# Causal masking inside the stick-breaking attention: from a per-tile GpSimd select to a precomputed bound applied on VectorE

A Trainium2 kernel in Tile, reviewed for correctness before it was run.

## The reference

~~~python
import jax, jax.numpy as jnp
from jax import lax
import numpy as np
D_MODEL = 2048
BATCH = 1
SEQ = 256
DEPTH = 2
CHUNK = 64
N_EVEN = (DEPTH + 1) // 2
N_ODD = DEPTH // 2
D_A = D_MODEL // 2
A_HEADS = 8
A_HEAD_DIM = D_A // A_HEADS
CONV_W = 4
LRU_C = 8.0
D_B = D_MODEL // 2
B_GROUPS = 8
B_GROUP_DIM = D_B // B_GROUPS
B_BLOCK = 128
C_HEADS = 8
C_HEAD_DIM = (D_MODEL // 2) // C_HEADS
D_C = C_HEADS * C_HEAD_DIM
SB_QBLOCK = 128
D_D = D_MODEL // 2
POOL_WINDOWS = (2, 4, 8, 16)
D_GROUPS = len(POOL_WINDOWS)
D_GROUP_DIM = D_D // D_GROUPS
D_FF = -(-8 * D_MODEL // (3 * 256)) * 256
ALPHA = (2 * DEPTH) ** 0.25
BETA = (8 * DEPTH) ** -0.25
EPS = 1e-5
kernel_name = "hybrid_rglru_gmlp_stickbreak_pool_deepnorm"
def layer_norm(x, g, b):
    xf = x.astype(jnp.float32)
    mu = xf.mean(-1, keepdims=True)
    var = jnp.square(xf - mu).mean(-1, keepdims=True)
    return ((xf - mu) * lax.rsqrt(var + EPS) * g + b).astype(x.dtype)
def adaln_terms(c, w, b):
    m = jax.nn.silu(c) @ w + b
    return jnp.split(m[:, None, :], 6, axis=-1)
def causal_dwconv(x, w, b):
    k, ch = w.shape
    y = lax.conv_general_dilated(x, w[:, None, :], window_strides=(1,), padding=((k - 1, 0),),
                                 dimension_numbers=('NWC', 'WIO', 'NWC'), feature_group_count=ch)
    return y + b
def rg_lru(x, w_r, b_r, w_i, b_i, lam):
    bsz, s, _ = x.shape
    xh = x.reshape(bsz, s, A_HEADS, A_HEAD_DIM)
    r = jax.nn.sigmoid(jnp.einsum('bshd,hde->bshe', xh, w_r) + b_r).reshape(bsz, s, D_A)
    i = jax.nn.sigmoid(jnp.einsum('bshd,hde->bshe', xh, w_i) + b_i).reshape(bsz, s, D_A)
    log_a = LRU_C * r.astype(jnp.float32) * jax.nn.log_sigmoid(lam.astype(jnp.float32))
    a = jnp.exp(log_a)
    u = jnp.sqrt(-jnp.expm1(2.0 * log_a)) * (i * x).astype(jnp.float32)
    def combine(lhs, rhs):
        a1, b1 = lhs
        a2, b2 = rhs
        return a1 * a2, a2 * b1 + b2
    _, h = lax.associative_scan(combine, (a, u), axis=1)
    return h.astype(x.dtype)
def chunk_spatial_gate(u, v, ln_g, ln_b, w_s, b_s):
    bsz, s, _ = v.shape
    v = layer_norm(v, ln_g, ln_b)
    vb = v.reshape(bsz, s // B_BLOCK, B_BLOCK, B_GROUPS, B_GROUP_DIM)
    pos = jnp.arange(B_BLOCK) // CHUNK
    mask = pos[None, :] <= pos[:, None]
    w = jnp.where(mask, w_s, 0.0)
    sv = jnp.einsum('gts,bnsgd->bntgd', w, vb) + b_s.T[:, :, None]
    return u * sv.reshape(bsz, s, D_B)
def stick_breaking_attention(q, k, v):
    s = q.shape[2]
    scale = C_HEAD_DIM ** -0.5
    outs = []
    for blk in range(s // SB_QBLOCK):
        q0 = blk * SB_QBLOCK
        q1 = q0 + SB_QBLOCK
        z = jnp.einsum('bhtd,bhsd->bhts', q[:, :, q0:q1], k[:, :, :q1]).astype(jnp.float32) * scale
        causal = jnp.arange(q1)[None, :] < jnp.arange(q0, q1)[:, None]
        log_1m = jnp.where(causal, jax.nn.log_sigmoid(-z), 0.0)
        between = lax.cumsum(log_1m, axis=3, reverse=True) - log_1m
        weight = jnp.where(causal, jnp.exp(jax.nn.log_sigmoid(z) + between), 0.0)
        outs.append(jnp.einsum('bhts,bhsd->bhtd', weight.astype(v.dtype), v[:, :, :q1]))
    return jnp.concatenate(outs, axis=2)
def multiscale_pool(x, w_g, scale):
    bsz, s, _ = x.shape
    xg = x.reshape(bsz, s, D_GROUPS, D_GROUP_DIM).astype(jnp.float32)
    cs = jnp.concatenate([jnp.zeros_like(xg[:, :1]), jnp.cumsum(xg, axis=1)], axis=1)
    t = jnp.arange(s)[:, None]
    win = jnp.array(POOL_WINDOWS)[None, :]
    lo = jnp.maximum(t + 1 - win, 0)
    cnt = jnp.minimum(t + 1, win).astype(jnp.float32)
    window_sum = cs[:, 1:] - cs[:, lo, jnp.arange(D_GROUPS)[None, :]]
    p = window_sum / cnt[None, :, :, None] - xg
    y = jnp.einsum('bsgd,gde->bsge', p.astype(x.dtype), w_g)
    return y.reshape(bsz, s, D_D) * scale
def mixer_ab(h, w_in, conv_w, conv_b, w_r, b_r, w_i, b_i, lam, vn_g, vn_b, w_s, b_s, w_out):
    z = h @ w_in
    xa, ga, ub, vb = jnp.split(z, [D_A, 2 * D_A, 2 * D_A + D_B], axis=-1)
    ya = rg_lru(causal_dwconv(xa, conv_w, conv_b), w_r, b_r, w_i, b_i, lam) * jax.nn.gelu(ga)
    yb = chunk_spatial_gate(jax.nn.gelu(ub), jax.nn.gelu(vb), vn_g, vn_b, w_s, b_s)
    return jnp.concatenate([ya, yb], axis=-1) @ w_out
def mixer_cd(h, w_in, w_pool, pool_scale, w_out):
    bsz, s, _ = h.shape
    z = h @ w_in
    q, k, v, p = jnp.split(z, [D_C, 2 * D_C, 3 * D_C], axis=-1)
    heads = lambda t: t.reshape(bsz, s, C_HEADS, C_HEAD_DIM).transpose(0, 2, 1, 3)
    yc = stick_breaking_attention(heads(q), heads(k), heads(v)).transpose(0, 2, 1, 3).reshape(bsz, s, D_C)
    yd = multiscale_pool(p, w_pool, pool_scale)
    return jnp.concatenate([yc, yd], axis=-1) @ w_out
def swiglu(h, w_gate, w_up, w_down):
    return (jax.nn.silu(h @ w_gate) * (h @ w_up)) @ w_down
def setup_inputs(seed: int = 0) -> dict:
    key = jax.random.key(seed)
    ks = jax.random.split(key, 32)
    nrm = lambda k, shape, s: jax.random.normal(k, shape, jnp.float32) * s
    d = D_MODEL
    a0 = jax.random.uniform(ks[12], (N_EVEN, D_A), jnp.float32, 0.9, 0.999)
    sig = a0 ** (1.0 / LRU_C)
    cd_w_in = nrm(ks[20], (N_ODD, d, 3 * D_C + D_D), d ** -0.5)
    cd_w_in = cd_w_in.at[:, :, 2 * D_C:3 * D_C].multiply(BETA)
    return {
        "x": nrm(ks[0], (BATCH, SEQ, d), 1.0),
        "c": nrm(ks[1], (BATCH, d), 1.0),
        "ada_w": nrm(ks[2], (DEPTH, d, 6 * d), 0.5 * d ** -0.5),
        "ada_b": nrm(ks[3], (DEPTH, 6 * d), 0.01),
        "norm_g": 1.0 + nrm(ks[4], (DEPTH, 2, d), 0.01),
        "norm_b": nrm(ks[5], (DEPTH, 2, d), 0.01),
        "ffn_w_gate": nrm(ks[6], (DEPTH, d, D_FF), d ** -0.5),
        "ffn_w_up": nrm(ks[7], (DEPTH, d, D_FF), BETA * d ** -0.5),
        "ffn_w_down": nrm(ks[8], (DEPTH, D_FF, d), BETA * D_FF ** -0.5),
        "ab_w_in": nrm(ks[9], (N_EVEN, d, 2 * D_A + 2 * D_B), d ** -0.5),
        "ab_conv_w": nrm(ks[10], (N_EVEN, CONV_W, D_A), CONV_W ** -0.5),
        "ab_conv_b": nrm(ks[11], (N_EVEN, D_A), 0.01),
        "ab_w_r": nrm(ks[13], (N_EVEN, A_HEADS, A_HEAD_DIM, A_HEAD_DIM), A_HEAD_DIM ** -0.5),
        "ab_b_r": nrm(ks[14], (N_EVEN, A_HEADS, A_HEAD_DIM), 0.01),
        "ab_w_i": nrm(ks[15], (N_EVEN, A_HEADS, A_HEAD_DIM, A_HEAD_DIM), A_HEAD_DIM ** -0.5),
        "ab_b_i": nrm(ks[16], (N_EVEN, A_HEADS, A_HEAD_DIM), 0.01),
        "ab_lambda": jnp.log(sig) - jnp.log1p(-sig),
        "ab_vnorm_g": 1.0 + nrm(ks[17], (N_EVEN, D_B), 0.01),
        "ab_vnorm_b": nrm(ks[18], (N_EVEN, D_B), 0.01),
        "ab_w_s": nrm(ks[19], (N_EVEN, B_GROUPS, B_BLOCK, B_BLOCK), 0.5 * B_BLOCK ** -0.5),
        "ab_b_s": 1.0 + nrm(ks[21], (N_EVEN, B_GROUPS, B_BLOCK), 0.01),
        "ab_w_out": nrm(ks[22], (N_EVEN, D_A + D_B, d), BETA * (D_A + D_B) ** -0.5),
        "cd_w_in": cd_w_in,
        "cd_w_pool": nrm(ks[23], (N_ODD, D_GROUPS, D_GROUP_DIM, D_GROUP_DIM), D_GROUP_DIM ** -0.5),
        "cd_pool_scale": 1.0 + nrm(ks[24], (N_ODD, D_D), 0.01),
        "cd_w_out": nrm(ks[25], (N_ODD, D_C + D_D, d), BETA * (D_C + D_D) ** -0.5),
    }
def reference(x, c, ada_w, ada_b, norm_g, norm_b, ffn_w_gate, ffn_w_up, ffn_w_down,
              ab_w_in, ab_conv_w, ab_conv_b, ab_w_r, ab_b_r, ab_w_i, ab_b_i, ab_lambda,
              ab_vnorm_g, ab_vnorm_b, ab_w_s, ab_b_s, ab_w_out,
              cd_w_in, cd_w_pool, cd_pool_scale, cd_w_out):
    for layer in range(DEPTH):
        shift1, scale1, gate1, shift2, scale2, gate2 = adaln_terms(c, ada_w[layer], ada_b[layer])
        j = layer // 2
        h = x * (1.0 + scale1) + shift1
        if layer % 2 == 0:
            out = mixer_ab(h, ab_w_in[j], ab_conv_w[j], ab_conv_b[j], ab_w_r[j], ab_b_r[j],
                           ab_w_i[j], ab_b_i[j], ab_lambda[j], ab_vnorm_g[j], ab_vnorm_b[j],
                           ab_w_s[j], ab_b_s[j], ab_w_out[j])
        else:
            out = mixer_cd(h, cd_w_in[j], cd_w_pool[j], cd_pool_scale[j], cd_w_out[j])
        x = layer_norm(ALPHA * x + (1.0 + gate1) * out, norm_g[layer, 0], norm_b[layer, 0])
        h = x * (1.0 + scale2) + shift2
        ffn_out = swiglu(h, ffn_w_gate[layer], ffn_w_up[layer], ffn_w_down[layer])
        x = layer_norm(ALPHA * x + (1.0 + gate2) * ffn_out, norm_g[layer, 1], norm_b[layer, 1])
    return x
_first_inputs = setup_inputs
def setup_inputs(seed=0):
    import zlib
    import numpy as np
    out = dict(_first_inputs(seed))
    spreads = {}
    factors = {'ada_b': 5.539,
     'norm_g': 2.821,
     'norm_b': 2.784,
     'ab_conv_b': 8.0,
     'ab_b_r': 8.0,
     'ab_b_i': 8.0,
     'ab_vnorm_g': 8.0,
     'ab_vnorm_b': 8.0,
     'ab_b_s': 8.0,
     'cd_pool_scale': 8.0}
    for name, (base, spread) in spreads.items():
        noise = np.random.default_rng([zlib.crc32(name.encode()), seed]).standard_normal(out[name].shape)
        drawn = base * np.exp(spread * noise) if base else spread * noise
        out[name] = __import__('jax').numpy.asarray(drawn.astype(out[name].dtype))
    for name, factor in factors.items():
        out[name] = (out[name] * factor).astype(out[name].dtype)
    return out
_narrow_inputs = setup_inputs
def setup_inputs(seed=0):
    out = dict(_narrow_inputs(seed))
    wider = {'norm_b': 3.68,
     'ab_w_r': 3.37,
     'ab_b_r': 12.0,
     'ab_b_i': 12.0,
     'ab_vnorm_g': 12.0,
     'ab_vnorm_b': 12.0,
     'ab_b_s': 6.82,
     'cd_pool_scale': 6.97}
    for name, times in wider.items():
        mean = out[name].mean()
        out[name] = (mean + times * (out[name] - mean)).astype(out[name].dtype)
    return out
_drawn_inputs = setup_inputs
def setup_inputs(seed=0):
    import zlib
    import numpy as np
    out = dict(_drawn_inputs(seed))
    spreads = {}
    factors = {'ab_b_r': 4.806}
    for name, (base, spread) in spreads.items():
        noise = np.random.default_rng([zlib.crc32(name.encode()), seed]).standard_normal(out[name].shape)
        drawn = base * np.exp(spread * noise) if base else spread * noise
        out[name] = __import__('jax').numpy.asarray(drawn.astype(out[name].dtype))
    for name, factor in factors.items():
        out[name] = (out[name] * factor).astype(out[name].dtype)
    return out
~~~

## The kernel before

This version passed the check below.

Parts that the change does not touch are left out, as marked.

~~~python
from contextlib import ExitStack, nullcontext
import concourse.bass as bass
import concourse.tile as tile
from concourse import bass_utils, mybir
from concourse._compat import with_exitstack
F32 = mybir.dt.float32
F32R = mybir.dt.float32r
AF = mybir.ActivationFunctionType
ALU = mybir.AluOpType
PSUM = bass.MemoryType.PSUM
P = 128
S = 256
D = 2048
KB = D // P
CH = 4
NB = 512
FF = 5632
NPAN = FF // NB
HEADS = 8
ALPHA = 4.0 ** 0.25
EPS = 1e-5
QSCALE = 128.0 ** -0.5
WINDOWS = (2, 4, 8, 16)
RATE_E = 1.0
RAW_GA = (0, 1)
RAW_OUT = (0, 1)
PAD = 16
FOLD = 2
BY_DMA = ('t3', 't4')
_VEC = {}
# ... lines 31 to 35 left out
NVEC = _off
@with_exitstack
def trunk_kernel(ctx, tc, I, out):
    nc = tc.nc
    V, A, G, T = nc.vector, nc.scalar, nc.gpsimd, nc.tensor
    def pool(name, bufs, **kw):
        return ctx.enter_context(tc.tile_pool(name=name, bufs=bufs, **kw))
# ... lines 43 to 51 left out
    silc = const.tile([P, D], F32, name="silc")
    nc.sync.dma_start(silc[0:1, :], I["c"])
    vec = const.tile([P, NVEC], F32, name="vec")
    nc.sync.dma_start(vec, I["vec"])
    ident = const.tile([P, P], F32, name="ident")
    negu = const.tile([P, P], F32, name="negu")
    ones = const.tile([P, P], F32, name="ones")
    G.memset(ones, 1.0)
    nones = const.tile([P, P], F32, name="nones")
    G.memset(nones, -1.0)
    mhalf = const.tile([P, 1], F32, name="mhalf")
    G.memset(mhalf, -0.5)
    half = const.tile([P, 1], F32, name="half")
# ... lines 65 to 71 left out
    def split(src, hp, lp, shape, hname, lname):
        h = hp.tile(shape, F32R, name=hname)
        l = lp.tile(shape, F32R, name=lname)
# ... lines 75 to 78 left out
    for l in range(2):
        for s in range(2):
            for nm in ("sc", "sh", "gt"):
                mods[l, s, nm] = const.tile([P, KB], F32, name=f"m{l}{s}{nm}")
    def ada_dot(acc, l, idx, kb):
        w = p_raw.tile([P, D], F32, name="w")
# ... lines 85 to 90 left out
    def ada_final(acc, l, s, nm, idx, k0, n):
# ... lines 92 to 99 left out
        if nm == "sh" and ln >= 0:
            sc = mods[l, s, "sc"][:, k0:k0 + n]
            t4 = p_t.tile([P, n], F32, name="t4")
# ... lines 103 to 105 left out
    def ada_tiles(l, s, part, q, n=CH):
        for nm, idx in (("sc", 3 * s + 1), ("sh", 3 * s)) if part == "s" else (("gt", 3 * s + 2),):
            acc = p_t.tile([P, n, 2], F32, name="ga")
# ... lines 109 to 123 left out
    def load_raw(src):
        w = p_raw.tile([P, 4, NB], F32, name="w")
        nc.sync.dma_start(w, src)
        return w
    def room_in(*names):
        def get(i):
            pl, name = names[i]
            return pl.tile([P, 2, NB], F32R, name=name)
# ... lines 132 to 171 left out
    def acc_bank():
        return psum["acc"].tile([P, NB], F32, name="acc")
# ... lines 174 to 226 left out
    def transposed(src, n):
        pt = psum["aux"].tile([P, n, P], F32, name="aux")
# ... lines 229 to 231 left out
    def rows(l, s):
        rg = p_row.tile([P, D], F32, name="rg")
        nc.sync.dma_start(rg, I["norm_g"][l, s:s + 1, :].partition_broadcast(P))
        rb = p_row.tile([P, D], F32, name="rb")
# ... lines 236 to 238 left out
    def gate_rows(l, s):
        gb = p_row.tile([P, D], F32, name="gb")
        pt = psum["aux"].tile([KB, P], F32, name="aux")
        T.transpose(pt, mods[l, s, "gt"], ident)
        g16 = p_t.tile([KB, P], F32, name="g16")
        A.activation(g16, pt, AF.Copy)
        if l == 0 and s == 0:
            for c in range(4):
                pt = psum["aux"].tile([P, CH, P], F32, name="aux")
# ... lines 248 to 253 left out
        gd = p_d.tile([1, D], F32, name="gd")
# ... lines 255 to 257 left out
    def make_resid(x, key, stats):
        def evac(nb, tb, bk, between=None, now=False):
            cs = slice(nb * NB, nb * NB + NB)
            e = p_t.tile([P, NB], F32, name="t512")
# ... lines 262 to 279 left out
    def norm_stats(stats):
        mv = p_t.tile([P, 2], F32, name="mv")
        V.bn_aggr(mv, stats)
        rs = p_t.tile([P, 1], F32, name="rs")
# ... lines 284 to 286 left out
    ENGINES = {nc.vector.engine, nc.scalar.engine, nc.tensor.engine}
    def normalize(l, s, x, stats, group2, src2, once, now=range(4)):
# ... lines 289 to 307 left out
        def chunk(tb, c):
            hx = p_t.tile([P, CH, P], F32, name="t512")
            affine(hx, tb, c)
            halves(hx, tb, c)
        def close(group, finish_, banks, evac, early):
            n0, n1 = group
            with tc.manual_schedule(engines=ENGINES):
# ... lines 315 to 325 left out
                r["xs"] = [(p_xs.tile([P, CH, S], F32R, name="xh"), p_xs.tile([P, CH, S], F32R, name="xl"))
# ... lines 327 to 329 left out
                hx = p_t.tile([P, CH, S], F32, name="hx0", bufs=1)
# ... lines 331 to 386 left out
    def fold_tokens(pool_, xs, room):
        sx = [pool_.tile([P, 3, CH, P], F32R, name=n) for n in ("sxh", "sxl")]
# ... lines 389 to 406 left out
    def folded(src, pans, xs, tokens, emit):
# ... lines 408 to 416 left out
        def t512(name="t512"):
            return p_t.tile([P, NB], F32, name=name)
        def transient():
            return psum["aux"].tile([P, NB], F32, name="aux")
# ... lines 421 to 425 left out
        for pan in pans:
            g, u = 2 * pan, 2 * pan + 1
            b11 = load_raw(src(g, 0))
            b12 = p_row.tile([P, 4, NB], F32, name="rg")
# ... lines 430 to 443 left out
            t = p_row.tile([P, 4, NB], F32, name="rb")
# ... lines 445 to 478 left out
    def ffn(l, ln, resid, x, pump, passes, finish):
        xs = ln["xs"]
        with tc.tile_pool(name=f"hid{l}", bufs=1) as p_hid:
            hid = [p_hid.tile([P, CH, S], F32, name=f"hid{c}") for c in range(NPAN)]
# ... lines 483 to 485 left out
            def evac_gu(nb, tb, bk, part=None):
                pan, up = divmod(nb, 2)
                if not up:
                    sg = p_t.tile([P, NB], F32, name=f"sg{tb}")
# ... lines 490 to 508 left out
            if passes is not None:
# ... lines 510 to 519 left out
                for ch in range(4):
                    linear(groups, (ch,), src, lambda gi, c: xs[c], (stash, add, add, final)[ch],
                           pump=passes[ch] if ch < 3 else pump, opened=ln["banks"] if ch == 0 else None, hold=ln["hold"] if ch == 0 else None)
                    if ch < 3:
                        drain_all(passes[ch])
            p1 = FOLD if l else NPAN
            parts = {gi: range(4 * gi // min(4, p1 - p0), 4 * (gi + 1) // min(4, p1 - p0)) for gi in range(min(4, p1 - p0))}
            def after(gi):
                for part in parts.get(gi, ()):
# ... lines 529 to 531 left out
            tokens = []
            linear([(2 * p, 2 * p + 1) for p in range(p0, p1)], range(4), src, lambda gi, ch: xs[ch], evac_gu,
                   after=after, pump=pump if l == 0 else None, opened=ln["banks"] if p0 == 0 else None,
                   hold=ln["hold"] if p0 == 0 else None)
            if p1 < NPAN:
                folded(src, range(p1, NPAN), xs, tokens, emit)
            rg, rb = rows(l, 1)
            if l == 0:
# ... lines 540 to 542 left out
            stats = [p_t.tile([P, 4, 6], F32, name=f"st{tb}") for tb in range(2)]
            res, close = finish(stats, rg, rb)
            linear([(0, 1), (2, 3)], range(NPAN), lambda nb, ch: I["wd"][l, nb, ch],
                   lambda gi, ch: xs_split(hid[slot(ch)]), make_resid(x, (l, 1), stats),
                   pump=pump, close=close, spare=room_in(*((p_hid, f"hid{i}") for i in range(8))))
        return res
    def out_proj(l, y, x, w, pump, room, now=range(4)):
        late_rows = []
        if l:
            gate_rows(l, 0)
        stats = [p_t.tile([P, 4, 6], F32, name=f"st{tb}") for tb in range(2)]
        ys = {}
        def stat(gi, ch):
            if ch not in ys:
                ys[ch] = xs_split(y[ch])
            return ys[ch]
        nxt = ffn_src(l)
        ln = normalize(l, 0, x, stats, (0, 1), nxt, l == 0, now)
        linear([(0, 1), (2, 3)], (2, 3, 0, 1), lambda nb, ch: w[nb, ch], stat, make_resid(x, (l, 0), stats), pump=pump,
               close=ln["close"], spare=room_in(*room) if room else None,
               raw=lambda gi, ci, nb: y[(2, 3, 0, 1)[ci]] if l == 0 and gi == 0 and 2 * ci + nb in RAW_OUT else None)
        def resid(part):
            if part == 0:
                late_rows.extend(rows(l, 0))
            residual(x, *late_rows, part)
        return ln, resid
    def lru_rate():
        n = HEADS
        lam = vc("lam", 0, n)
        w = const.tile([P, 7, n], F32, name="lru")
        ab, gs, s1, s2, pl, rate, decay = (w[:, i] for i in range(7))
        V.scalar_tensor_tensor(ab, lam, -1.0, lam, op0=ALU.mult, op1=ALU.max)
        A.activation(gs, ab, AF.Sigmoid, scale=-1.0)
        V.tensor_scalar(s1, gs, -1.0, 2.0, op0=ALU.mult, op1=ALU.add)
        V.reciprocal(s1, s1)
        V.tensor_tensor(s1, s1, gs, op=ALU.mult)
        V.tensor_tensor(s2, s1, s1, op=ALU.mult)
        V.tensor_scalar(pl, s2, 1.0 / 17, None, op0=ALU.mult)
        for k in (15, 13, 11, 9, 7, 5, 3):
            V.scalar_tensor_tensor(pl, pl, 1.0 / k, s2, op0=ALU.add, op1=ALU.mult)
        V.scalar_tensor_tensor(pl, pl, 1.0, s1, op0=ALU.add, op1=ALU.mult)
        V.tensor_scalar(ab, lam, -1.0, 0.0, op0=ALU.mult, op1=ALU.max)
        V.tensor_scalar(pl, pl, 8.0, None, op0=ALU.mult)
        V.scalar_tensor_tensor(rate, ab, 4.0, pl, op0=ALU.mult, op1=ALU.add)
        V.tensor_scalar(decay, rate, -2.0, None, op0=ALU.mult)
        return rate, decay
    def mixer_ab(pump):
        with ExitStack() as st:
            p1 = st.enter_context(tc.tile_pool(name="ab1", bufs=1))
            y = [p1.tile([P, CH, S], F32, name=f"y{c}") for c in range(4)]
            scr = p_res.tile([P, 2, D], F32, name="x")
            vg = scr[:, 0].rearrange("p (a b) -> p a b", a=2)
            wri = scr[:, 1].rearrange("p (g h e) -> p g h e", g=2, h=HEADS)
            wst = p1.tile([P, HEADS, P], F32, name="wst")
            rg = p_row.tile([P, 1024], F32, name="rg")
            rb = p_row.tile([P, 1024], F32, name="rb")
            ug = p1.tile([P, 2, 1024], F32, name="ug")
            vst = [p_t.tile([P, 2, 6], F32, name=f"vs{tb}") for tb in range(2)]
            xat, xs = {}, []
            src = lambda nb, ch: I["w_ab"][nb, ch]
            xa_sb = [y[j].rearrange("p (t a) b -> p t (a b)", t=2) for j in range(2)]
            dst = {7: vg[:, :, NB:], 4: ug[:, :, 0:NB], 5: ug[:, :, NB:]}
            with tc.tile_pool(name="pshead", bufs=1, space=PSUM) as p8, tc.tile_pool(name="hraw", bufs=3) as p_hr:
                head = [(nb, tb) for nb in (0, 1, 6) for tb in range(2)]
                banks = {k: p8.tile([P, NB], F32, name=f"hd{k[0]}{k[1]}") for k in head}
                def stream(nb, ch):
                    hl = load_w(src(nb, ch))
                    for tb in range(2):
                        bk = p8.tile([P, NB], F32, name=f"hs{tb}")
                        products(bk, xs[ch], hl, tb, range(2), True, True)
                        d = dst[nb][:, tb]
                        if ch == 0:
                            A.activation(d, bk, AF.Copy)
                        else:
                            V.tensor_tensor(d, d, bk, op=ALU.add)
                        if ch == 3:
                            A.activation(d, d, AF.Gelu_apprx_tanh)
                spread(silc, 4, lambda i: p8.tile([P, NB], F32, name=f"hs{i % 2}"), AF.Silu)
                for kb in range(KB):
                    ch, k = divmod(kb, CH)
                    xt = y[ch]
                    ada = ada_tiles(0, 0, "s", kb, 1)
                    if kb == 0:
                        drain(ada)
                    if kb == 4:
                        rate = lru_rate()
                    if k == 0:
                        nc.sync.dma_start(xt, I["xT"][:, 4 * ch:4 * ch + 4])
                    w = p_hr.tile([P, 3, NB], F32, name="w")
                    nc.sync.dma_start(w, I["w_hd"][kb])
                    drain(ada)
                    sc, sh = (mods[0, 0, n][:, kb:kb + 1] for n in ("sc", "sh"))
                    V.tensor_scalar(xt[:, k], xt[:, k], sc, sh, op0=ALU.mult, op1=ALU.add)
                    for i, (nb, tb) in enumerate(head):
                        T.matmul(banks[nb, tb], xt[:, k, tb * P:tb * P + P], w[:, i // 2], start=kb == 0, stop=kb == KB - 1)
                    if k == 3:
                        xs.append(xs_split(xt))
                    elif ch > 0:
                        stream((7, 4, 5)[k], ch - 1)
                nc.sync.dma_start(ident, I["ident"])
                nc.sync.dma_start(negu, I["negu"])
                nc.sync.dma_start(rg[0:1, :], I["vn_g"])
                nc.sync.dma_start(rb[0:1, :], I["vn_b"])
                for row in (rg, rb):
                    spread(row, 2, lambda i: p8.tile([P, NB], F32, name=f"hs{i % 2}"), AF.Copy)
                for nb, tb in head:
                    if nb < 2:
                        A.activation(xa_sb[nb][:, tb], banks[nb, tb], AF.Copy)
                    else:
                        A.activation(vg[:, tb, 0:NB], banks[nb, tb], AF.Gelu_apprx_tanh)
                for nb in (7, 4, 5):
                    stream(nb, 3)
                    pump()
                nc.sync.dma_start(wri[:, 0], I["w_r"])
                nc.sync.dma_start(wri[:, 1], I["w_i"])
                nc.sync.dma_start(wst, I["w_s"])
                G.memset(wst[64:P, :, 0:64], 0.0)
            open_psum()
            p2 = st.enter_context(tc.tile_pool(name="ab2", bufs=1))
            def rg_lru(j):
                xa = xat[j]
                xc = p2.tile([P, CH, S], F32, name="xc")
                for i in range(CH):
                    h = 4 * j + i
                    A.activation(xc[:, i], xa[:, i, 0:S], AF.Identity, scale=vc("cw", h), bias=vc("cb", h))
                    for k in range(1, 4):
                        V.scalar_tensor_tensor(xc[:, i], xa[:, i, k:k + S], vc("cw", 8 * k + h), xc[:, i],
                                               op0=ALU.mult, op1=ALU.add)
                rt = p2.tile([P, CH, S], F32, name="rt")
                ii = p2.tile([P, CH, S], F32, name="ii")
                ra = p2.tile([P, CH, S], F32, name="ra")
                for i in range(CH):
                    h = 4 * j + i
                    pr = psum["aux"].tile([P, 2, S], F32, name="aux")
                    for g in range(2):
                        T.matmul(pr[:, g], wri[:, g, h], xc[:, i], start=True, stop=True)
                    A.activation(rt[:, i], pr[:, 0], AF.Sigmoid, bias=vc("br", h))
                    end = A.activation(ii[:, i], pr[:, 1], AF.Sigmoid, bias=vc("bi", h))
                with tc.issue_after(end.ins):
                    for i in range(CH):
                        h = 4 * j + i
                        A.activation(ra[:, i], rt[:, i], AF.Exp, scale=rate[1][:, h:h + 1])
                        A.activation(rt[:, i], rt[:, i], AF.Tanh, scale=rate[0][:, h:h + 1])
                V.tensor_tensor(ii, ii, xc, op=ALU.mult)
                A.activation(rt, rt, AF.Sqrt)
                V.scalar_tensor_tensor(rt, ra, 1.0, rt, op0=ALU.add, op1=ALU.mult)
                V.tensor_tensor(ii, ii, rt, op=ALU.mult)
                for i in range(CH):
                    V.tensor_tensor_scan(y[j][:, i], ra[:, i], ii[:, i], 0.0, op0=ALU.mult, op1=ALU.add)
            def evac(nb, tb, bk):
                j = nb - 2
                ts = slice(tb * P, tb * P + P)
                e = p_t.tile([P, NB], F32, name="t512")
                A.activation(e, bk, AF.Gelu_apprx_tanh)
                pt = transposed(e, 4)
                V.tensor_tensor(y[j][:, :, ts], y[j][:, :, ts], pt, op=ALU.mult)
            def spatial(j):
                for tb in range(2):
                    pt = psum["aux"].tile([P, CH, P], F32, name="aux")
                    for i in range(CH):
                        g = 4 * j + i
                        T.matmul(pt[:, i], wst[:, g], vg[:, tb, g * P:(g + 1) * P], start=True, stop=True)
                    e = p_t.tile([P, CH, P], F32, name="t512")
                    for i in range(CH):
                        g = 4 * j + i
                        V.scalar_tensor_tensor(e[:, i], pt[:, i], vc("bs", g), ug[:, tb, g * P:(g + 1) * P],
                                               op0=ALU.add, op1=ALU.mult)
                    pt = transposed(e.rearrange("p a b -> p (a b)"), 4)
                    A.activation(y[2 + j][:, :, tb * P:(tb + 1) * P], pt, AF.Copy)
            def conv_in(j):
                xat[j] = p2.tile([P, CH, 3 + S], F32, name=f"xat{j}")
                G.memset(xat[j][:, :, 0:3], 0.0)
                for tb in range(2):
                    pt = transposed(xa_sb[j][:, tb], 4)
                    A.activation(xat[j][:, :, 3 + tb * P:3 + tb * P + P], pt, AF.Copy)
            def v_norm():
                for tb in range(2):
                    for j in range(2):
                        V.bn_stats(vst[tb][:, j], vg[:, tb, j * NB:(j + 1) * NB])
                    mean, rs = norm_stats(vst[tb])
                    V.scalar_tensor_tensor(vg[:, tb], vg[:, tb], mean, rg, op0=ALU.subtract, op1=ALU.mult)
                    V.scalar_tensor_tensor(vg[:, tb], vg[:, tb], rs, rb, op0=ALU.mult, op1=ALU.add)
            todo = {1: lambda: (conv_in(0), conv_in(1)), 2: lambda: rg_lru(0), 4: v_norm,
                    5: lambda: (spatial(0), spatial(1)), 6: lambda: rg_lru(1)}
            count = [0]
            def pump2():
                count[0] += 1
                pump()
                if count[0] in todo:
                    todo[count[0]]()
            linear([(2, 3)], (2, 3, 0, 1), src, lambda gi, ch: xs[ch], evac, pump=pump2,
                   raw=lambda gi, ci, nb: y[2 + ci] if ci < 2 and 2 * ci + nb - 2 in RAW_GA else None)
            x = p_res.tile([P, 2, D], F32, name="x")
            nc.sync.dma_start(x, I["x"])
            return x, out_proj(0, y, x, I["w_ab_out"], pump, (), (0,))
    def mixer_cd(ln, x, resid, pump):
        xs = ln["xs"]
        with tc.tile_pool(name="cd1", bufs=1) as p1, tc.tile_pool(name="cd2", bufs=2) as p2:
            y = [p1.tile([P, CH, S], F32, name=f"y{c}") for c in range(4)]
            qt, kt, vt, late = {}, {}, {}, []
            rows_ = {}
            def load_pool():
                wp = p_row.tile([P, 4, 2, S], F32, name="rg")
                nc.sync.dma_start(wp, I["w_pool"])
                rows_["wp"] = wp
                rows_["v"] = p_row.tile([P, 2, 2, NB], F32, name="rb")
            pt_ = {}
            def pooling(j):
                px = pt_[j]
                for i in range(2):
                    g = 2 * j + i
                    w = WINDOWS[g]
                    src = px[:, 2 * i:2 * i + 2]
                    cur = src
                    sh = 1
                    while sh < w:
                        nx = p2.tile([P, 2, PAD + S], F32, name="win")
                        V.tensor_tensor(nx[:, :, 2 * sh - 1:], cur[:, :, 2 * sh - 1:],
                                        cur[:, :, sh - 1:PAD + S - sh], op=ALU.add)
                        cur = nx
                        sh *= 2
                    pp = p2.tile([P, 2, S], F32, name="pp")
                    V.scalar_tensor_tensor(pp, cur[:, :, PAD:], 1.0 / w, src[:, :, PAD:], op0=ALU.mult, op1=ALU.subtract)
                    n = w - 1
                    for k in range(2):
                        V.tensor_tensor(pp[:, k, 0:n], cur[:, k, PAD:PAD + n], vc("icnt", 0, n), op=ALU.mult)
                    V.tensor_tensor(pp[:, :, 0:n], pp[:, :, 0:n], src[:, :, PAD:PAD + n], op=ALU.subtract)
                    pr = psum["aux"].tile([P, 2, S], F32, name="aux")
                    for e in range(2):
                        for k in range(2):
                            T.matmul(pr[:, e], rows_["wp"][:, g, k, e * P:(e + 1) * P], pp[:, k], start=k == 0, stop=k == 1)
                    for e in range(2):
                        A.activation(y[2 + j][:, 2 * i + e], pr[:, e], AF.Copy, scale=vc("psc", 2 * g + e))
            def attention(j, hs):
                Q, K, VT = qt[j], kt[j], vt[j]
                zs, bs = [], []
                for i in hs:
                    pz = psum["aux"].tile([P, 384], F32, name="aux")
                    T.matmul(pz[:, 0:S], K[:, i, 0:P], Q[:, i], start=True, stop=True)
                    T.matmul(pz[:, S:384], K[:, i, P:S], Q[:, i, P:S], start=True, stop=True)
                    z = p2.tile([P, 384], F32, name="z")
                    A.activation(z, pz, AF.Copy)
                    th = p2.tile([P, 384], F32, name="th")
                    A.activation(th, z, AF.Tanh, scale=0.5)
                    V.scalar_tensor_tensor(th, th, -1.0, th, op0=ALU.mult, op1=ALU.max)
                    zs.append(z)
                    bs.append(th)
                for n, i in enumerate(hs):
                    z, sp = zs[n], bs[n]
                    A.activation(sp, sp, AF.Ln, scale=0.5, bias=half)
                    V.scalar_tensor_tensor(sp, z, 0.0, sp, op0=ALU.max, op1=ALU.subtract)
                    mask(sp)
                    pz = psum["aux"].tile([P, 384], F32, name="aux")
                    T.matmul(pz[:, 0:P], negu, sp[:, 0:P], start=True, stop=True)
                    T.matmul(pz[:, P:S], negu, sp[:, P:S], start=True, stop=False)
                    T.matmul(pz[:, P:S], nones, sp[:, S:384], start=False, stop=True)
                    T.matmul(pz[:, S:384], negu, sp[:, S:384], start=True, stop=True)
                    V.tensor_tensor(z, z, pz, op=ALU.add)
                for n, i in enumerate(hs):
                    w = zs[n]
                    A.activation(w, w, AF.Exp)
                    mask(w)
                    o = psum["aux"].tile([P, S], F32, name="aux")
                    T.matmul(o[:, 0:P], VT[:, 0, i * P:(i + 1) * P], w[:, 0:P], start=True, stop=True)
                    T.matmul(o[:, P:S], VT[:, 0, i * P:(i + 1) * P], w[:, P:S], start=True, stop=False)
                    T.matmul(o[:, P:S], VT[:, 1, i * P:(i + 1) * P], w[:, S:384], start=False, stop=True)
                    A.activation(y[j][:, i], o, AF.Copy)
            def mask(t):
                for c in (0, S):
                    G.affine_select(t[:, c:c + P], t[:, c:c + P], pattern=[[1, P]], compare_op=ALU.is_gt, fill=0.0,
                                    base=0, channel_multiplier=-1)
            def evac(nb, tb, bk):
                kind, j = divmod(nb, 2)
                ts = slice(tb * P, tb * P + P)
                if kind == 2:
                    if tb == 0:
                        vt[j] = rows_["v"][:, j]
                    A.activation(vt[j][:, tb], bk, AF.Copy)
                    if tb == 1:
                        late.append(("a", j))
                    return
                e = p_t.tile([P, NB], F32, name="t512")
                if kind == 0:
                    A.activation(e, bk, AF.Copy, scale=QSCALE)
                else:
                    A.activation(e, bk, AF.Copy)
                pt = transposed(e, 4)
                if kind == 3:
                    if tb == 0:
                        pt_[j] = p1.tile([P, CH, PAD + S], F32, name=f"pt{j}")
                        G.memset(pt_[j][:, :, 0:PAD], 0.0)
                    V.tensor_copy(pt_[j][:, :, PAD + tb * P:PAD + tb * P + P], pt)
                    if tb == 1:
                        late.append(("p", j))
                else:
                    dst, nm = (qt, "q") if kind == 0 else (kt, "k")
                    if tb == 0:
                        dst[j] = p1.tile([P, CH, S], F32, name=f"{nm}t{j}")
                    V.tensor_copy(dst[j][:, :, ts], pt)
            def after(gi):
                n = count[0]
                if gi == 0:
                    load_pool()
                    todo.update({n + 2: lambda: pooling(0), n + 5: lambda: pooling(1), **{n + 7 + i: (lambda i=i: resid(i)) for i in range(4)}})
                elif gi == 1:
                    todo.update({n + 1: lambda: attention(0, (0, 1)), n + 4: lambda: attention(0, (2, 3))})
                else:
                    attention(1, (0, 1))
                    attention(1, (2, 3))
            todo, count = {}, [0]
            def pump2():
                count[0] += 1
                pump()
                if count[0] in todo:
                    todo[count[0]]()
            linear([(6, 7), (0, 2, 4), (1, 3, 5)], range(4), lambda nb, ch: I["w_cd"][nb, ch],
                   lambda gi, ch: xs[ch], evac, after=after, pump=pump2, opened=ln["banks"], hold=ln["hold"])
            return out_proj(1, y, x, I["w_cd_out"], pump, [(p1, n) for n in ("y0", "y1", "y2", "y3", "qt0", "qt1", "kt0", "kt1")])
    class Hook:
        def __init__(self, pump, todo):
            self.gen, self.pump, self.todo, self.count = pump.gen, pump, todo, 0
        def __call__(self):
            self.count += 1
            self.pump()
            if self.count in self.todo:
                self.todo[self.count]()
    class Pump:
        def __init__(self, units, rate):
            self.gen, self.rate, self.owed = chain(units), rate, 0.0
        def __call__(self):
            self.owed += self.rate
            while self.owed >= 1:
                drain(self.gen, 1)
                self.owed -= 1
    def drain_all(p):
        drain(p.gen)
    G1, G2, S2 = ([(0, "g", q) for q in range(4)], [(1, "g", q) for q in range(4)], [(1, "s", q) for q in range(4)])
    S1 = [(0, "s", q) for q in range(4)]
    def units(l, *lists):
        return [(l,) + u for li in lists for u in li]
    early = Pump(units(0, G1) + [lambda: gate_rows(0, 0)] + units(0, S2[:1]), RATE_E)
    rest = Pump(units(0, G2) + units(1, S1, G1), 0.65)
    late = Pump(units(1, S2), 0.84)
    last = Pump(units(1, G2), 1.0)
    x, (ln, resid) = mixer_ab(early)
    drain_all(early)
    def next_chunk(q):
        return Pump(units(0, S2[q:q + 1]) + [lambda: (ln["chunk"](0, q), ln["chunk"](1, q))], 1.0)
    mid = [next_chunk(q) for q in (1, 2, 3)]
    def finish0(stats, rg, rb):
        n = normalize(0, 1, x, stats, (6, 7), lambda nb, ch: I["w_cd"][nb, ch], False)
        return (n, lambda part: residual(x, rg, rb, part)), n["close"]
    ln1, resid = ffn(0, ln, resid, x, rest, mid, finish0)
    drain_all(rest)
    ln2, resid = mixer_cd(ln1, x, resid, late)
    drain_all(late)
    def finish1(stats, rg, rb):
        def tail(tb):
            mean, rs = norm_stats(stats[tb])
            cols = [slice(c * NB, c * NB + NB) for c in range(4)]
            for c, cs in enumerate(cols):
                V.scalar_tensor_tensor(x[:, tb, cs], x[:, tb, cs], mean, rg[:, cs], op0=ALU.subtract, op1=ALU.mult)
                if c:
                    finish(tb, rs, cols[c - 1])
            finish(tb, rs, cols[3])
        def finish(tb, rs, cs):
            V.scalar_tensor_tensor(x[:, tb, cs], x[:, tb, cs], rs, rb[:, cs], op0=ALU.mult, op1=ALU.add)
            nc.sync.dma_start(out[tb * P:(tb + 1) * P, cs], x[:, tb, cs])
        def close(group, finish_, banks, evac, early):
            n0, n1 = group
            with tc.manual_schedule(engines=ENGINES):
                for tb in range(2):
                    for nb in group:
                        finish_(nb, tb)
                evac(n0, 0, banks[n0, 0], now=True)
                evac(n1, 0, banks[n1, 0], now=True)
                tail(0)
                evac(n0, 1, banks[n0, 1], now=True)
                evac(n1, 1, banks[n1, 1], now=True)
                tail(1)
        return None, close
    ffn(1, ln2, resid, x, last, None, finish1)
    drain_all(last)
def _layout(i):
    import numpy as np
    f = {k: np.asarray(v) for k, v in i.items()}
    def wt(w):
        k, n = w.shape
        return w.reshape(k // 512, 4, P, n // NB, NB).transpose(3, 0, 2, 1, 4)
    def cols(v):
        return v.reshape(-1, P).T
    r = {"c": f["c"]}
    r["ada_w"] = f["ada_w"].transpose(0, 2, 1).reshape(2, 6, KB, P, D)
    ng, nb_ = f["norm_g"].reshape(4, D)[:3], f["norm_b"].reshape(4, D)[:3]
    icnt = np.broadcast_to((np.float32(1.0) / np.arange(1, 17, dtype=np.float32))[None], (P, 16))
    r["vec"] = np.concatenate(
        [cols(ng), cols(nb_), cols(f["ab_conv_w"]), cols(f["ab_conv_b"]), cols(f["ab_b_r"]),
         cols(f["ab_b_i"]), cols(f["ab_lambda"]), cols(f["ab_b_s"]), cols(f["cd_pool_scale"]), icnt, cols(f["ada_b"])], axis=1)
    r["ident"] = np.eye(P, dtype=np.float32)
    r["negu"] = -np.tril(np.ones((P, P), np.float32))
    x = f["x"][0]
    r["x"] = x.reshape(2, P, D).transpose(1, 0, 2)
    r["xT"] = x.T.reshape(KB, P, S).transpose(1, 0, 2)
    r["norm_g"], r["norm_b"] = f["norm_g"], f["norm_b"]
    r["vn_g"], r["vn_b"] = f["ab_vnorm_g"], f["ab_vnorm_b"]
    r["w_r"] = f["ab_w_r"][0].transpose(1, 0, 2)
    r["w_i"] = f["ab_w_i"][0].transpose(1, 0, 2)
    r["w_s"] = f["ab_w_s"][0].transpose(2, 0, 1)
    r["w_pool"] = f["cd_w_pool"][0].reshape(4, 2, P, 256).transpose(2, 0, 1, 3)
    wi = f["ab_w_in"][0]
    r["w_hd"] = np.concatenate([wi[:, :1024], wi[:, 3072:3584]], axis=1).reshape(KB, P, 3, NB)
    r["w_ab"], r["w_ab_out"] = wt(f["ab_w_in"][0]), wt(f["ab_w_out"][0])
    r["w_cd"], r["w_cd_out"] = wt(f["cd_w_in"][0]), wt(f["cd_w_out"][0])
    for n, s in (("wg", "ffn_w_gate"), ("wu", "ffn_w_up"), ("wd", "ffn_w_down")):
        r[n] = np.stack([wt(f[s][0]), wt(f[s][1])])
    return {k: np.ascontiguousarray(v) for k, v in r.items()}
def kernel(**inputs):
    import concourse.bacc as bacc
    arrays = _layout(inputs)
    nc = bacc.Bacc("TRN2", target_bir_lowering=False, num_devices=1, dynamic_dma_scratch_size=1024)
    aps = {n: nc.dram_tensor(f"in_{n}", a.shape, mybir.dt.from_np(a.dtype), kind="ExternalInput").ap()
           for n, a in arrays.items()}
    out = nc.dram_tensor("out_y", (S, D), F32, kind="ExternalOutput").ap()
    with tile.TileContext(nc) as tc:
        trunk_kernel(tc, aps, out)
    r = bass_utils.run_bass_kernel_spmd(nc, [{f"in_{n}": a for n, a in arrays.items()}], core_ids=[0])
    return r.results[0]["out_y"].reshape(1, S, D)
~~~

## The change

The attention masks each softplus tile and each weight tile on its two diagonal 128×128 blocks. The change builds one constant tile, `upper`, that holds infinity where the query index is above the key index and zero elsewhere. `mask` then takes a single VectorE minimum over both blocks at once. Since both masked quantities are non-negative, the minimum leaves the causal entries as they are and sets the rest to zero, which replaces two GpSimd selects per call.

~~~diff
--- before.py
+++ after.py
@@ -739,8 +739,11 @@
         xs = ln["xs"]
         with tc.tile_pool(name="cd1", bufs=1) as p1, tc.tile_pool(name="cd2", bufs=2) as p2:
             y = [p1.tile([P, CH, S], F32, name=f"y{c}") for c in range(4)]
             qt, kt, vt, late = {}, {}, {}, []
+            upper = p1.tile([P, 2, P], F32, name="upper")
+            G.memset(upper, float("inf"))
+            G.affine_select(upper, upper, pattern=[[0, 2], [1, P]], compare_op=ALU.is_gt, fill=0.0, base=0, channel_multiplier=-1)
             rows_ = {}
             def load_pool():
                 wp = p_row.tile([P, 4, 2, S], F32, name="rg")
                 nc.sync.dma_start(wp, I["w_pool"])
@@ -807,11 +810,10 @@
                     T.matmul(o[:, P:S], VT[:, 0, i * P:(i + 1) * P], w[:, P:S], start=True, stop=False)
                     T.matmul(o[:, P:S], VT[:, 1, i * P:(i + 1) * P], w[:, S:384], start=False, stop=True)
                     A.activation(y[j][:, i], o, AF.Copy)
             def mask(t):
-                for c in (0, S):
-                    G.affine_select(t[:, c:c + P], t[:, c:c + P], pattern=[[1, P]], compare_op=ALU.is_gt, fill=0.0,
-                                    base=0, channel_multiplier=-1)
+                d = t.rearrange("p (a b) -> p a b", b=P)[:, 0:3:2]
+                V.tensor_tensor(d, d, upper, op=ALU.min)
             def evac(nb, tb, bk):
                 kind, j = divmod(nb, 2)
                 ts = slice(tb * P, tb * P + P)
                 if kind == 2:
~~~

## The check

The check is the build for the chip, then a run in the instruction-level simulator with its race detector on. The run must end, and the outputs must be finite and agree with the reference within bounds. The ways it can end:

A. it passes
B. a data race: two accesses to the same memory (SBUF, PSUM or DRAM) that nothing orders, a PSUM bank conflict among them
C. a semaphore race: a wait that different increments can meet, or an increment or clear that is not ordered with a wait and can change what the wait sees
D. deadlock or hang: instructions wait on each other for ever, whether the build finds the cycle, the simulator stops, or the run times out
E. NaN or inf turns up in an output or on the way
F. wrong values: finite, but they differ from the reference by more than the check allows
G. a read of memory that was never written or still holds another tile's data, or an access out of bounds
H. the build refuses the kernel: no space, an operand or instruction that the hardware rules do not allow, or a check of the builder such as low-precision accumulation
I. the chip stops the program with an error

## The review, before the run

**Values of the new mask.** `upper` is memset to `float("inf")`. The select then keeps it where `b - p > 0` and fills 0.0 elsewhere. That is the same predicate as the old `pattern=[[1, P]]`, `channel_multiplier=-1`, repeated over two blocks by the `[0, 2]` term. The diagonal is masked in both versions.

The minimum equals the old select only if the masked entries are at least 0.
- For `sp`: `th` becomes |tanh(z/2)|. `Ln(0.5*|th|+0.5)` has an argument in [0.5, 1], so it is at most 0. `max(z,0)` minus it is softplus(z), at least 0, so the minimum with 0 gives 0.
- For `w`: the tile comes from `AF.Exp`, so it is at least 0 and the minimum gives 0.
- On masked rows the matmul with `negu` sums only masked `sp` entries, so the exponent there is plain z, which is moderate. No NaN arises that the old select would have hidden.

If every instruction accepts infinity, the numbers agree with the old kernel.

**View.** `t` is `[P, 384]`, and `rearrange(..., b=P)` gives `[P, 3, 128]`. `[:, 0:3:2]` picks blocks 0 and 2, that is columns 0–127 and 256–383. These are the old `c in (0, S)`, and the shape `[P, 2, 128]` equals `upper`. A stepped slice appears nowhere else in the visible code, so a small doubt remains about the builder.

**Engine rules.** Both inputs are fp32 in SBUF and start at partition 0, so there is no quadrant mismatch. The operation is in place with identical input and output patterns. No PSUM operand is involved.

**Ordering.** `upper` is written twice on GpSimd and read on VectorE. `sp` and `w` go from ScalarE/VectorE to VectorE, then to TensorE. All are pool tiles, so Tile derives the waits. The in-place GpSimd select reads what the memset wrote on the same partitions, and Tile tracks that too. No manual semaphore is touched.

**Slots and deadlock.** `upper` has its own tag in `cd1` with one buffer and is never reallocated. Its memset waits for whatever held that memory in the FFN, as the later `pt{j}` memset does. Nothing in the FFN waits on it.

**Space.**
- `cd1` was 16384 (y) + 16384 (q, k) + 8704 (pt) = 41472 bytes per partition.
- `cd2` is 2 × (2176 + 2048 + 1536 + 1536) = 14592, for a sum of 56064.
- The new tile adds 1024, giving 57088.
- The FFN pool holds 11 × 4096 = 45056. If the two `sxh`/`sxl` tiles of 6144 live there, it reaches 57344, so the mixer would still not be the peak.

The pool that receives those tiles is not visible, and `dynamic_dma_scratch_size=1024` suggests that space is tight. Some risk of a refusal stays.

**Uninitialised reads.** All 384 columns of `sp` and `w` are written before masking. `upper` is fully written by the memset.

**Least trusted place.** This is `G.memset(upper, float("inf"))`. It puts infinities in all 256 columns of every partition, and the select keeps them above the diagonal. Every `V.tensor_tensor(d, d, upper, op=ALU.min)` reads them again.

Everything visible in the old version is finite: |tanh| stays within 1, the Ln argument is at least 0.5, and the exponents are small. The old kernel's pass therefore says nothing about tolerance of infinity. The minimum never returns infinity, since d is finite, so the output would be clean. A check that looks at intermediate values would still see the constant at its first write or read. An infinite immediate might also trip the builder's serialisation. A large finite constant such as 3e38 would mask equally well and avoid both questions.

Chances: A 0.32, B 0.01, C 0.01, D 0.02, E 0.49, F 0.03, G 0.01, H 0.10, I 0.01.

Forecast: E

## The result

The version produced NaN or inf.

~~~text
NonfiniteError: upper_7966 has 32768 nonfinite elements, 100%
~~~

## The repair

A later version passed the same check. Against the failing version:

~~~diff
--- before.py
+++ after.py
@@ -735,19 +735,19 @@
             x = p_res.tile([P, 2, D], F32, name="x")
             nc.sync.dma_start(x, I["x"])
             return x, out_proj(0, y, x, I["w_ab_out"], pump, (), (0,))
     def mixer_cd(ln, x, resid, pump):
         xs = ln["xs"]
         with tc.tile_pool(name="cd1", bufs=1) as p1, tc.tile_pool(name="cd2", bufs=2) as p2:
             y = [p1.tile([P, CH, S], F32, name=f"y{c}") for c in range(4)]
             qt, kt, vt, late = {}, {}, {}, []
             upper = p1.tile([P, 2, P], F32, name="upper")
-            G.memset(upper, float("inf"))
+            G.memset(upper, 3.4028234e38)
             G.affine_select(upper, upper, pattern=[[0, 2], [1, P]], compare_op=ALU.is_gt, fill=0.0, base=0, channel_multiplier=-1)
             rows_ = {}
             def load_pool():
                 wp = p_row.tile([P, 4, 2, S], F32, name="rg")
                 nc.sync.dma_start(wp, I["w_pool"])
                 rows_["wp"] = wp
                 rows_["v"] = p_row.tile([P, 2, 2, NB], F32, name="rb")
             pt_ = {}
             def pooling(j):
~~~

## Why

The fault is one line, the constant's first write:

`G.memset(upper, float("inf"))`

`upper` is declared `[P, 2, P]`, so it holds 128 × 2 × 128 = 32768 elements. The memset writes infinity to every one of them. The tool reports "upper_7966 has 32768 nonfinite elements, 100%", which is that count exactly.

The count also dates the report. After the next line, `G.affine_select(upper, upper, pattern=[[0, 2], [1, P]], compare_op=ALU.is_gt, fill=0.0, ...)`, infinity stays only where the column index exceeds the partition index. On partition p that is 127 − p columns per block. The total is 8128 per block and 16256 over both blocks, about half the tile.

If the select writes its 0.0 fill whatever its input holds, a report of 100% therefore describes the tile between the memset and the finished select. The check fired on the constant itself, before any attention value had met it. Whether it fired when the memset wrote or when the select read its input is not settled by the message.

The 100% might also suggest a tile that was never written, since the simulator fills such memory with NaN. The code rules that out: the memset names the whole tile and comes before the select in program order. The repair also changes nothing but the memset's value, and it passes.

The repair replaces `float("inf")` with `3.4028234e38`. In fp32 that value rounds to the largest finite number, so the tile is finite from its first write. The mask still does its work. Where `upper` holds the large constant, `V.tensor_tensor(d, d, upper, op=ALU.min)` returns d for every finite d. Where `upper` holds 0.0, it returns 0, because the softplus tile and the `Exp` tile are non-negative.

This cures what the check objects to and is not a way round it, because no infinity is left anywhere in the mask. The old and new constants mask finite data alike. They differ for a d of positive infinity, which the new constant would clamp to the largest finite value. Such a value could come from an overflowing `Exp`, and the clamp would hide it from later reads of the tile; the check may still see it at the `Exp` write. That case was not run.

The lines the repair leaves alone are cleared by its pass: the two-block select pattern, the stepped view `t.rearrange("p (a b) -> p a b", b=P)[:, 0:3:2]`, the in-place minimum, the move from GpSimd to VectorE, and the 1024 bytes per partition that `upper` adds to `cd1`.

The evidence does not settle whether an infinite constant would have given right outputs had the check not looked at intermediate tiles. The failing version stopped too early to show it.

## On a chip

Nothing shown says that a chip would object. By ordinary arithmetic the minimum of a finite value and infinity is the finite value, so the masking should come out the same; this rests on the code and was not run. No skill page states how GpSimd's select or VectorE's minimum treats infinity, so only the checker is known to object.

## The review in hindsight

The review chose the right letter and the right line. The deciding step was to separate the final values from the intermediate ones: "The minimum never returns infinity, since d is finite, so the output would be clean. A check that looks at intermediate values would still see the constant at its first write or read."

It also saw that the old kernel's pass gave no evidence about infinity, since its visible values were all finite. It noted that the memset fills all 256 columns of every partition, which is the 100% that the tool printed. The remedy it named, "A large finite constant such as 3e38", is in substance the repair that passed.

Two of its further doubts, the stepped slice and the space, were marked as doubts. Both were cleared by the repaired version, which keeps those lines.

## What to carry to other kernels

When a mask is turned from a select into a minimum or maximum against a constant tile, check the constant as well as the result: the check here covers values "on the way" and stopped at a constant holding infinity. For a minimum on an fp32 tile the largest finite fp32 value bounds finite data just as well, and the version that used it passed; check too that the masked data are non-negative, as here, since otherwise a minimum with 0.0 does not set them to zero. When a tool prints a count of bad elements, compare it with the tile's size after each writing instruction; here 32768 matched the memset, while a select that fills 0.0 as written would have left 16256.
